# A change to a kernel

A Trainium2 kernel in Tile. Each change is traced through the code before it is run; then its result is given, and at the end why.

## The inputs

From the reference program:

~~~python
D_MODEL = 1024
BATCH = 1
SEQ = 256
DEPTH = 2
ATT_HEAD_DIM = 64
ATT_HEADS = D_MODEL // ATT_HEAD_DIM
ATT_WIDTH = ATT_HEADS * ATT_HEAD_DIM
ROT_DIM = ATT_HEAD_DIM // 4
ROPE_THETA = 500000.0
MOBA_BLOCK = 256
MOBA_TOPK = 3
MOBA_Q_CHUNK = 16
SSM_EXPAND = 2
D_INNER = SSM_EXPAND * D_MODEL
SSM_HEAD_DIM = 64
SSM_HEADS = D_INNER // SSM_HEAD_DIM
SSM_GROUPS = 8
SSM_STATE = 128
SSM_CONV = 4
SSM_CHUNK = 256
XBC_DIM = D_INNER + 2 * SSM_GROUPS * SSM_STATE
D_FF = 4 * D_MODEL
ALPHA = (2 * DEPTH) ** 0.25
BETA = (8 * DEPTH) ** -0.25
LN_EPS = 1e-5
RMS_EPS = 1e-5
IN_SPLITS = (ATT_WIDTH, ATT_WIDTH, ATT_WIDTH, D_INNER, XBC_DIM, SSM_HEADS, D_MODEL, D_MODEL)
IN_WIDTH = sum(IN_SPLITS)
kernel_name = 'moba_ssd_gated_hybrid_deepnorm'
_drawn_inputs = setup_inputs
def setup_inputs(seed: int = 0) -> dict:
    key = jax.random.key(seed)
    ks = jax.random.split(key, 20)
    f32 = jnp.float32
    def nrm(k, shape, scale):
        return jax.random.normal(k, shape, f32) * scale
    x = jax.random.normal(ks[0], (BATCH, SEQ, D_MODEL), f32)
    start = jax.random.randint(ks[1], (BATCH, 1), 0, 1024)
    positions = (start + jnp.arange(SEQ)[None, :]).astype(jnp.int32)
    ln1_g = 1.0 + nrm(ks[2], (DEPTH, D_MODEL), 0.02)
    ln1_b = nrm(ks[3], (DEPTH, D_MODEL), 0.02)
    w_in = nrm(ks[4], (DEPTH, D_MODEL, IN_WIDTH), D_MODEL ** -0.5)
    conv_w = nrm(ks[5], (DEPTH, SSM_CONV, XBC_DIM), SSM_CONV ** -0.5)
    conv_b = nrm(ks[6], (DEPTH, XBC_DIM), 0.01)
    u = jax.random.uniform(ks[7], (DEPTH, SSM_HEADS), f32)
    dt0 = jnp.exp(u * (math.log(0.1) - math.log(0.001)) + math.log(0.001))
    dt_bias = dt0 + jnp.log(-jnp.expm1(-dt0))
    a_log = jnp.log(jax.random.uniform(ks[8], (DEPTH, SSM_HEADS), f32, 1.0, 16.0))
    d_skip = 1.0 + nrm(ks[9], (DEPTH, SSM_HEADS), 0.1)
    ssm_norm_w = 1.0 + nrm(ks[10], (DEPTH, D_INNER), 0.02)
    w_attn_proj = nrm(ks[11], (DEPTH, ATT_WIDTH, D_MODEL), BETA * ATT_WIDTH ** -0.5)
    w_ssm_proj = nrm(ks[12], (DEPTH, D_INNER, D_MODEL), BETA * D_INNER ** -0.5)
    w_out = nrm(ks[13], (DEPTH, D_MODEL, D_MODEL), BETA * D_MODEL ** -0.5)
    ln2_g = 1.0 + nrm(ks[14], (DEPTH, D_MODEL), 0.02)
    ln2_b = nrm(ks[15], (DEPTH, D_MODEL), 0.02)
    w_up = nrm(ks[16], (DEPTH, D_MODEL, D_FF), D_MODEL ** -0.5)
    w_down = nrm(ks[17], (DEPTH, D_FF, D_MODEL), BETA * D_FF ** -0.5)
    return {'x': x, 'positions': positions, 'ln1_g': ln1_g, 'ln1_b': ln1_b, 'w_in': w_in,
            'conv_w': conv_w, 'conv_b': conv_b, 'dt_bias': dt_bias, 'a_log': a_log,
            'd_skip': d_skip, 'ssm_norm_w': ssm_norm_w, 'w_attn_proj': w_attn_proj,
            'w_ssm_proj': w_ssm_proj, 'w_out': w_out, 'ln2_g': ln2_g, 'ln2_b': ln2_b,
            'w_up': w_up, 'w_down': w_down}
def setup_inputs(seed=0):
    import zlib
    import numpy as np
    out = dict(_drawn_inputs(seed))
    spreads = {}
    factors = {'conv_b': 8.0, 'd_skip': 5.714, 'ssm_norm_w': 22.735, 'w_attn_proj': 3.102}
    for name, (base, spread) in spreads.items():
        noise = np.random.default_rng([zlib.crc32(name.encode()), seed]).standard_normal(out[name].shape)
        drawn = base * np.exp(spread * noise) if base else spread * noise
        out[name] = __import__('jax').numpy.asarray(drawn.astype(out[name].dtype))
    for name, factor in factors.items():
        out[name] = (out[name] * factor).astype(out[name].dtype)
    return out
~~~

## The kernel

This version passes the check below. Parts that the changes do not touch are left out, as marked.

~~~python
import math
from collections import defaultdict
from contextlib import ExitStack
import numpy as np
import concourse.bass as bass
import concourse.tile as tile
from concourse import mybir
from concourse._compat import with_exitstack
F32 = mybir.dt.float32
F32R = mybir.dt.float32r
I32 = mybir.dt.int32
AF = mybir.ActivationFunctionType
OP = mybir.AluOpType
D = 1024
S = 256
DEPTH = 2
ALPHA = float(np.float32((2 * DEPTH) ** 0.25))
EPS = 1e-5
# ... lines 19 to 36 stand in the diff
    rest = 2.0 * math.pi
    out = []
    for _ in range(n):
        if rest == 0.0:
            break
        e = math.floor(math.log2(abs(rest)))
        q = 2.0 ** (e - bits + 1)
        p = round(rest / q) * q
        out.append(p)
# ... lines 46 to 48 left out
def trunk(ctx: ExitStack, tc: tile.TileContext, x, xT, pos, w, pch, hp, lnp, out):
    nc = tc.nc
    PSUM = bass.MemoryType.PSUM
    consts = ctx.enter_context(tc.tile_pool(name="consts", bufs=1))
    sb = ctx.enter_context(tc.tile_pool(name="sb", bufs=1))
    ps = ctx.enter_context(tc.tile_pool(name="ps", bufs=1, space=PSUM))
    dram = ctx.enter_context(tc.tile_pool(name="dram", bufs=1, space=bass.MemoryType.DRAM))
    ctx.enter_context(tc.manual_schedule())
    slots = {}
# ... lines 58 to 61 left out
    W = {}
    def at(s, fn, *a, **k):
        steps[int(s)].append(lambda: fn(*a, **k))
    busy = set()
    def res(s):
        s = int(s)
        while s in busy:
            s += 1
        busy.add(s)
        return s
    def u_tile(name, dt=F32, shape=(128, 2, CHUNK)):
        return sb.tile(list(shape), dt, name=name, tag="u", bufs=U_BUFS)
    def new_acc(name):
        return ps.tile([128, CHUNK], F32, name=name, tag="acc", bufs=4)
    def new_yav(name):
        return ps.tile([128, CHUNK], F32, name=name, tag="yav", bufs=2)
    def new_tmp(name):
        return ps.tile([128, CHUNK], F32, name=name, tag="tmp", bufs=2)
    raws = {}
    def load_half(key):
        L, h = key
        raws[key] = u_tile(f"raw{L}_{h}", shape=(128, HALF))
        nc.sync.dma_start(out=raws[key], in_=w[L * HALVES + h])
    def high_half(key):
        L, h = key
        hi = u_tile(f"whi{L}_{h}", F32R, (128, HALF))
        nc.scalar.copy(out=hi, in_=raws[key])
        W[key] = hi
    def low_half(key):
        L, h = key
        lo = u_tile(f"wlo{L}_{h}", F32R, (128, HALF))
        nc.vector.tensor_tensor(out=lo, in0=raws.pop(key), in1=W[key].bitcast(F32), op=OP.subtract)
        W[key] = (W[key], lo)
    def need(L, h, s, early=None):
        low = s - LOW_AHEAD if early is None else early
        lows[low].append((L, h))
        highs[low - 2].append((L, h))
        loads[low - 2 - LOAD_AHEAD].append((L, h))
    def mm3(o, xh, xl, wh, wl, first, last):
        nc.tensor.matmul(o, xh, wh, start=first, stop=False)
        nc.tensor.matmul(o, xh, wl, start=False, stop=False)
        nc.tensor.matmul(o, xl, wh, start=False, stop=last)
    def cols(base, L, h0, src, alloc, nk=KD, outer_from=None, quiet=False):
        g = {}
        outer_from = nk if outer_from is None else outer_from
        def one(t, k):
            if "o" not in g:
                g["o"] = alloc()
            wh, wl = W[L, h0 + k // 2]
            c = (k % 2) * CHUNK
            xh, xl, kk = src(k)
            mm3(g["o"][t], xh[:, kk, t * 128:t * 128 + 128], xl[:, kk, t * 128:t * 128 + 128],
                wh[:, c:c + CHUNK], wl[:, c:c + CHUNK], k == 0, k == nk - 1)
        def slot(pairs):
            for t, k in pairs:
                one(t, k)
        s = base
        for k in range(0, outer_from):
            if k % 2 == 0:
                need(L, h0 + k // 2, s)
            slots[s] = (slot, [(0, k), (1, k)])
            s += 1
        for t in range(2):
            for k in range(outer_from, nk, 2):
                if t == 0:
                    need(L, h0 + k // 2, s, base - 12 + k if quiet else None)
                slots[s] = (slot, [(t, k), (t, k + 1)])
                s += 1
        return g
    def acc_pair(name):
        def f():
            f.tile = [new_acc(name + "a"), new_acc(name + "b")]
            return f.tile
        return f
    def yav_pair(name):
        return lambda: [new_yav(name + "a"), new_yav(name + "b")]
    def rows(base, L, h0, k0, accs, src, outer=False):
        def one(t, n, k):
            wh, wl = W[L, h0 + k - k0]
            xh, xl, kk = src(k)
            mm3(accs()[n, t], xh[:, kk, t * 128:t * 128 + 128], xl[:, kk, t * 128:t * 128 + 128],
                wh[:, n * CHUNK:n * CHUNK + CHUNK], wl[:, n * CHUNK:n * CHUNK + CHUNK], k == 0, k == KF - 1)
        def slot(todo):
            for a in todo:
                one(*a)
        if not outer:
            for i in range(4):
                need(L, h0 + i, base + 2 * i)
                for t in range(2):
                    slots[base + 2 * i + t] = (slot, [(t, 0, k0 + i), (t, 1, k0 + i)])
            return
        for i in range(4):
            need(L, h0 + i, base + i // 2)
        s = base
        for t in range(2):
            for n in range(2):
                for i in (0, 2):
                    slots[s] = (slot, [(t, n, k0 + i), (t, n, k0 + i + 1)])
                    s += 1
    ident = consts.tile([128, 128], F32, name="ident")
    nc.gpsimd.memset(ident, 0.0)
    nc.gpsimd.affine_select(out=ident, in_=ident, pattern=[[-1, 128]], compare_op=OP.not_equal,
# ... lines 164 to 171 stand in the diff
        for c in (0, 256):
            nc.gpsimd.affine_select(out=cmask[:, c:c + 128], in_=cmask[:, c:c + 128], pattern=[[1, 128]],
                                    compare_op=OP.is_ge, fill=0.0, base=0, channel_multiplier=-1)
# ... lines 175 to 180 stand in the diff
                sb.tile([128, KD, S], F32R, name=name + "l", tag="xl", bufs=1))
    X = {}
    X[0] = new_x("x0")
    xraw = {}
    def load_x(j):
        xraw[j] = u_tile(f"xraw{j}", shape=(128, 2, S))
        nc.sync.dma_start(out=xraw[j], in_=xT[:, 2 * j:2 * j + 2, :])
    def split_x(j):
        hi = X[0][0][:, 2 * j:2 * j + 2, :]
        nc.scalar.copy(out=hi, in_=xraw[j])
        nc.vector.tensor_tensor(out=X[0][1][:, 2 * j:2 * j + 2, :], in0=xraw[j], in1=hi.bitcast(F32),
                                op=OP.subtract)
    def load_x_tok():
        nc.gpsimd.dma_start(out=x_tok, in_=x.rearrange("(t p) d -> p t d", p=128))
    cos2 = consts.tile([128, 2, 16], F32, name="cos2")
    sin2 = consts.tile([128, 2, 16], F32, name="sin2")
    def rope_tables():
        posi = consts.tile([128, 2], I32, name="posi")
        nc.gpsimd.dma_start(out=posi, in_=pos)
        posf = consts.tile([128, 2], F32, name="posf")
# ... lines 201 to 222 left out
    def split_psum(s, hi, lo, src):
        nc.scalar.copy(out=hi, in_=src)
        if s is None:
            nc.vector.tensor_tensor(out=lo, in0=src, in1=hi.bitcast(F32), op=OP.subtract)
            return
        at(s, lambda: nc.vector.tensor_tensor(out=lo, in0=src, in1=hi.bitcast(F32), op=OP.subtract))
    def new_T(name):
        return (u_tile(name + "h", F32R, (128, 4, S)), u_tile(name + "l", F32R, (128, 4, S)))
    def transpose_half(s, dst, src, t, j, name):
        tp = new_tmp(name).rearrange("p (k s) -> p k s", k=4)
        for k in range(4):
            nc.tensor.transpose(tp[:, k, :], src[:, k * 128:k * 128 + 128], ident)
        split_psum(s, dst[0][:, j:j + 4, t * 128:t * 128 + 128], dst[1][:, j:j + 4, t * 128:t * 128 + 128], tp)
    def transpose_pair(src, c, name):
        tp = new_tmp(name).rearrange("p (k s) -> p k s", k=2)
        for k in range(2):
            for t in range(2):
                nc.tensor.transpose(tp[:, k, t * 128:t * 128 + 128],
                                    src[:, t, c + k * 128:c + k * 128 + 128], ident)
        return tp
    def rstd_of(dst, src, n):
        nc.gpsimd.tensor_tensor(out=dst, in0=src, in1=mhalf[:, 0:n], op=OP.pow)
    class Norm:
# ... lines 246 to 248 left out
        def part(self, t, n):
# ... lines 250 to 252 left out
            xs = x_tok[:, t, n * CHUNK:n * CHUNK + CHUNK]
# ... lines 254 to 256 left out
        def scale(self, t):
# ... lines 258 to 261 left out
            for n in range(2):
                xs = x_tok[:, t, n * CHUNK:n * CHUNK + CHUNK]
                nc.vector.scalar_tensor_tensor(out=xs, in0=xs, scalar=mv[:, 0:1], in1=gb[n][:, 0, :],
                                               op0=OP.subtract, op1=OP.mult)
                nc.vector.scalar_tensor_tensor(out=xs, in0=xs, scalar=mv[:, 3:4], in1=gb[n][:, 1, :],
                                               op0=OP.mult, op1=OP.add)
                if self.final:
                    eng = nc.sync if n == 0 else nc.scalar
                    eng.dma_start(out=out[t * 128:t * 128 + 128, n * CHUNK:n * CHUNK + CHUNK], in_=xs)
        def turn(self, t, n):
            transpose_half(None, X[self.xn], x_tok[:, t, n * CHUNK:n * CHUNK + CHUNK], t, 4 * n,
                           f"{self.name}x{t}{n}")
    def load_ln(dst, L, which):
        for n in range(2):
            g = u_tile(f"ln{L}{which}{n}")
            for j in range(2):
                nc.gpsimd.dma_start(out=g[:, j, :], in_=_bcast_rows(
                    lnp, ((L * 2 + which) * 2 + j) * D + n * CHUNK, CHUNK))
            dst.append(g)
    def plan_layer(L):
        B = L * SLOTS
        P = {}
# ... lines 284 to 302 stand in the diff
            gemm_ct(P["dtp"][:, 0:S], 4, half)
        def dt_evac():
            P["dtc"] = sb.tile([32, S], F32, name=f"dtc{L}", tag="csT", bufs=2)
            nc.scalar.copy(out=P["dtc"], in_=P["dtp"][0:32, 0:S])
        def dt_tok():
            dtp = new_tmp(f"dtt{L}")
            for t in range(2):
                nc.tensor.transpose(dtp[:, t * 32:t * 32 + 32], P["dtc"][:, t * 128:t * 128 + 128],
                                    ident[0:32, 0:32])
            P["dtp"] = dtp
        def dt_softplus():
            hpt, dtp = P["hp"], P["dtp"]
            aneg = sb.tile([128, 32], F32, name=f"aneg{L}", tag="aneg", bufs=1)
            dt = sb.tile([128, 2, 32], F32, name=f"dt{L}", tag="dt", bufs=2)
            dw = sb.tile([128, 4, 64], F32, name=f"dw{L}", tag="dw", bufs=1)
            P["dt"] = dt
            dt2 = dt.rearrange("p t h -> p (t h)")
            nc.vector.tensor_tensor(out=dt, in0=dtp[:, 0:64].rearrange("p (t h) -> p t h", t=2),
                                    in1=hpt[:, 0, :].unsqueeze(1).to_broadcast([128, 2, 32]), op=OP.add)
            nc.vector.scalar_tensor_tensor(out=dw[:, 0, :], in0=dt2, scalar=-1.0, in1=dt2, op0=OP.mult, op1=OP.min)
# ... lines 323 to 339 left out
        def dt_sums():
# ... lines 341 to 347 left out
            P["csd"] = dram.tile([32, S], F32, name=f"csd{L}", tag="csd", bufs=2)
# ... lines 349 to 358 left out
        for half in range(2):
# ... lines 360 to 367 left out
        cacc, c4s = {}, {}
# ... lines 369 to 372 left out
        def conv_taps(i, first):
            if i % 4 == 0 and first:
                c4s[i // 4] = u_tile(f"cv{L}_{i // 4}", shape=(128, 4, S))
            pc, c, o = P["pc"], c4s[i // 4][:, i % 4, :], cacc[i][:, 0:S]
# ... lines 377 to 386 left out
        xs_t, cbm = {}, {}
        def xs_turn(b, t):
            if t == 0:
                xs_t[b] = u_tile(f"xs{L}{b}")
            tp = new_tmp(f"xtp{L}{b}{t}")
            for i in range(4):
                nc.tensor.transpose(tp[:, i * 128:i * 128 + 128], c4s[b][:, i, t * 128:t * 128 + 128], ident)
            nc.scalar.copy(out=xs_t[b][:, t, :], in_=tp)
        def cb_make(g):
            c4 = c4s[4 + g // 2]
            bt, ct = c4[:, 2 * (g % 2), :], c4[:, 2 * (g % 2) + 1, :]
            cp = new_tmp(f"cbp{L}{g}")
            nc.tensor.matmul(cp[:, 0:256], bt[:, 0:128], ct, start=True, stop=True)
            nc.tensor.matmul(cp[:, 256:384], bt[:, 128:256], ct[:, 128:256], start=True, stop=True)
            cbm[g] = sb.tile([128, 384], F32, name=f"cb{L}{g}", tag="cb", bufs=8)
            nc.vector.tensor_tensor(out=cbm[g], in0=cp[:, 0:384], in1=cmask, op=OP.mult)
        for i in range(32):
            need(L, 5 + i, XB + 2 * i)
            for half in range(2):
                slots[XB + 2 * i + half] = (conv_slot, i, half)
            at(XB + 2 * i + 2, conv_taps, i, True)
            at(XB + 2 * i + 3, conv_taps, i, False)
        for b in range(8):
            r = XB + 8 * b + 8
            at(r + 3, conv_silu, b)
            for j in range(2):
# ... lines 413 to 429 stand in the diff
            for t in range(2):
                nc.scalar.copy(out=tk[:, t, :], in_=f.tile[t])
        def qk_rope(which, c):
            tk = T[which + "s", c]
            rt = sb.tile([128, 2, 8, 16], F32, name=f"{which}r{L}{c}", tag="rope", bufs=1)
            t4 = tk.rearrange("p t (h d) -> p t h d", h=8)
            for o in range(2):
                nc.vector.tensor_tensor(
                    out=rt[:, :, :, 8 * o:8 * o + 8], in0=t4[:, :, :, 8 - 8 * o:16 - 8 * o],
                    in1=sin2[:, :, 8 * o:8 * o + 8].unsqueeze(2).to_broadcast([128, 2, 8, 8]), op=OP.mult)
            a = t4[:, :, :, 0:16]
            nc.vector.tensor_tensor(out=a, in0=a, in1=cos2.unsqueeze(2).to_broadcast([128, 2, 8, 16]), op=OP.mult)
            nc.vector.tensor_tensor(out=a, in0=a, in1=rt, op=OP.add)
        def qk_turn(which, c, j):
            if j == 0:
                T[which, c] = u_tile(f"{which}T{L}{c}", shape=(128, 4, S))
            tp = transpose_pair(T[which + "s", c], 256 * j, f"{which}tp{L}{c}{j}")
            eng = nc.scalar.copy if j == 0 else nc.vector.tensor_copy
            eng(out=T[which, c][:, 2 * j:2 * j + 2, :], in_=tp)
        def v_evac(c, f):
            T["v", c] = u_tile(f"v{L}{c}")
            for t in range(2):
# ... lines 452 to 535 stand in the diff
            E["pb", p] = sb.tile([128, 2, S], F32, name=f"pb{L}_{p}", tag="pb", bufs=3)
            nc.sync.dma_start(out=E["pb", p].rearrange("p i s -> p (i s)"),
                              in_=P["csd"][2 * p:2 * p + 2, :].rearrange("h s -> (h s)").partition_broadcast(128))
        def ss_seg(p):
            pb = E.pop(("pb", p))
            e = sb.tile([128, 2, 384], F32, name=f"ev{L}_{p}", tag="e3", bufs=2)
            cst = P["cst"]
            for i in range(2):
                h = 2 * p + i
                for t in range(2):
                    nc.vector.tensor_scalar(out=e[:, i, 256 * t:256 + 128 * t], in0=pb[:, i, 128 * t:256],
                                            scalar1=cst[:, t, h:h + 1], scalar2=0.0,
                                            op0=OP.subtract, op1=OP.min)
            E[p] = e
        def ss_exp(p):
            nc.scalar.activation(E[p], E[p], AF.Exp)
        def ss_mask(p):
            e, dt, cb = E[p], P["dt"], cbm[p // 2]
            for i in range(2):
                h = 2 * p + i
                for t in range(2):
                    r = slice(256 * t, 256 + 128 * t)
                    nc.vector.scalar_tensor_tensor(out=e[:, i, r], in0=e[:, i, r], scalar=dt[:, t, h:h + 1],
                                                   in1=cb[:, r], op0=OP.mult, op1=OP.mult)
# ... lines 560 to 622 stand in the diff
            at(s, ss_seg, p)
            at(s + 1, ss_exp, p)
            at(s + 3, ss_mask, p)
# ... lines 626 to 679 stand in the diff
            f = acc_pair(f"acc_o{L}{n}")
            fo.append(f)
            cols(B + 226 + 8 * n, L, 113 + 4 * n, lambda k: (*mT[k // 4], k % 4), f, outer_from=0)
        nm1 = Norm(f"la{L}", lambda n, t: fo[n].tile[t], lambda: gb1, 2 * L + 1, False)
        def new_x_at(i):
            X[i] = new_x(f"x{i}")
        at(B + 230, new_x_at, 2 * L + 1)
        at(B + 231, nm1.part, 0, 0)
        at(B + 234, nm1.part, 1, 0)
        for t in range(2):
            e = B + 238 + 4 * t
            at(e, nm1.part, t, 1)
            at(e, nm1.scale, t)
            at(e + 3, nm1.turn, t, 0)
            at(e + 4, nm1.turn, t, 1)
            busy.update((e + 3, e + 4))
        M = B + 242
        hT, hr = {}, {}
        msrc = lambda k: (X[2 * L + 1][0], X[2 * L + 1][1], k)
        def up_relu(c, t, o):
            if t == 0:
                hr[c] = u_tile(f"rl{L}{c}")
            nc.scalar.activation(hr[c][:, t, :], o, AF.Relu)
        def up_square(c, t):
            r = hr[c][:, t, :]
            nc.vector.tensor_tensor(out=r, in0=r, in1=r, op=OP.mult)
        def up_turn(s, t):
            if t == 0:
                hT[0] = new_T(f"hT{L}0")
            transpose_half(s, hT[0], hr[0][:, t, :], t, 0, f"hTt{L}{t}")
        g = cols(M, L, 121, msrc, yav_pair(f"up{L}0"), outer_from=0, quiet=True)
        for t in range(2):
            at(M + 8 + t, lambda t=t: up_relu(0, t, g["o"][t]))
            at(M + 10 + t, up_square, 0, t)
            r = res(M + 12 + t)
            at(r, up_turn, r + 1, t)
        ub = {}
        def up_slot(c, i, half):
# ... lines 718 to 724 stand in the diff
            nc.scalar.copy(out=hT[c][0][:, 2 * j:2 * j + 2, :], in_=hr[c][:, j, :].rearrange("p (k s) -> p k s", k=2))
        def up_low(c, j):
            nc.vector.tensor_tensor(out=hT[c][1][:, 2 * j:2 * j + 2, :],
                                    in0=hr[c][:, j, :].rearrange("p (k s) -> p k s", k=2),
                                    in1=hT[c][0][:, 2 * j:2 * j + 2, :].bitcast(F32), op=OP.subtract)
        for c in range(1, 8):
            base = M + 8 + 16 * (c - 1)
            for i in range(4):
                need(L, 125 + 8 * (c - 1) + i, base + 2 * i)
                for half in range(2):
                    slots[base + 2 * i + half] = (up_slot, c, i, half)
            for j in range(2):
                e = base + 4 + 4 * j
# ... lines 738 to 771 left out
    for L in range(DEPTH):
# ... lines 773 to 782 left out
    for d in (highs, lows):
        first = d.pop(-3)
        for j, key in enumerate(first):
            d[-3 + j].insert(0, key)
    for s in range(START, DEPTH * SLOTS + 10):
# ... lines 788 to 794 left out
            load_half(key)
        if s in slots:
            fn, *a = slots[s]
            fn(*a)
def _cols(m, c0, n):
    kb = m.shape[0] // 256
    a = m[:, c0:c0 + n * CHUNK].reshape(kb, 2, 128, n, CHUNK)
    return a.transpose(3, 0, 2, 1, 4).reshape(n * kb, 128, HALF)
# ... lines 803 to 809 stand in the diff
    X = 5120
    order = [128 * i for i in range(16)]
    for g in range(8):
# ... lines 813 to 831 stand in the diff
        for c in range(7):
            halves.append(_tiles(up, [(c + 1) * CHUNK + 128 * i for i in range(4)]))
            halves.append(down[4 * c:4 * c + 4])
# ... lines 835 to 842 stand in the diff
        "x": x,
        "xT": x.T.reshape(KD, 128, S).transpose(1, 0, 2),
        "pos": f["positions"].reshape(2, 128).T,
        "w": np.concatenate(halves, axis=0),
        "pch": np.stack(pch),
        "hp": np.stack(hp),
        "lnp": np.stack(lnp),
    }
def kernel(**inputs):
# ... lines 852 to 855 left out
    for name, a in _layout(inputs).items():
        a = np.ascontiguousarray(a)
        arrays[f"in_{name}_dram"] = a
        args.append(nc.dram_tensor(f"in_{name}_dram", a.shape, mybir.dt.from_np(a.dtype), kind="ExternalInput").ap())
    args.append(nc.dram_tensor("out_0_dram", (S, D), F32, kind="ExternalOutput").ap())
# ... lines 861 to 864 left out
~~~

## The check

Each version is built for the chip and then run in the instruction-level simulator with its race detector on. The run must end, and the outputs must be finite and agree with the reference within bounds. A version can fail by a data race, a semaphore race, a deadlock, NaN or inf, wrong values, a read of memory that it has not written, or a refusal by the build. The simulator fills memory that was never written with NaN and refuses most reads of bytes that still belong to an earlier tile. Tile gives a tile its slot at its first write; tiles of one tag take their slots in the order in which the code first writes them, while other ready work may be reordered; a deadlock over slots is found when the kernel is built. The race detector takes semaphore waits and drains, with what follows from them, as order. Queue order serves between TensorE's matmuls and transposes, except in the row-tile case below; on another engine it does not order a compute instruction's write after an earlier compute instruction's read, whatever the distance. It also counts as data races, when nothing orders them, two engines on one PSUM bank and 32-partition quadrant, reads included; two matmuls from different row tiles of one tiling mode into one bank and quadrant; and two Pool instructions in which different Q7 cores both read or both write the same 16 partitions, the cores being counted from each operand's start partition. A wait on an engine's compute instruction covers its earlier compute instructions. Most reads of SBUF or PSUM bytes last written under another tensor's name are refused, padding included.

## Change 1, to the kernel above

~~~diff
--- before.py
+++ after.py
@@ -19,18 +19,18 @@
 NEG = -1.0e30
 KD = D // 128
 CHUNK = 512
-NP = 32 * 5 + 16
+NP = 32 * 5 + 16 + 16
 HALVES = 185
 HALF = 1024
 KF = 32
 SLOTS = 370
-U_BUFS = 33
+U_BUFS = 31
 Y_BUFS = 4
 LOAD_AHEAD = 8
 LOW_AHEAD = 4
 START = -10
-AT0, AT_STRIDE = 102, 4.4
-SS0, SS_STRIDE = 80, 7.0
+AT0 = (95, 106, 117, 128, 139, 149, 159, 168)
+SS0, SS_STRIDE = 72, 6.9
 def _bcast_rows(ap, offset, n):
     return bass.AP(tensor=ap.tensor, offset=ap.offset + offset, ap=[[0, 128], [1, n]])
 def _two_pi_pieces(n, bits):
@@ -164,8 +164,8 @@
                             fill=1.0, base=0, channel_multiplier=1)
     cmask = consts.tile([128, 384], F32, name="cmask")
     amask = consts.tile([128, 384], F32, name="amask")
-    mhalf = consts.tile([128, 8], F32, name="mhalf")
-    junk = consts.tile([128, 256], F32, name="junk")
+    mhalf = consts.tile([128, S], F32, name="mhalf")
+    ones = consts.tile([128, 128], F32R, name="ones")
     def late_consts():
         nc.gpsimd.memset(cmask, 1.0)
         nc.gpsimd.memset(amask, 0.0)
@@ -175,6 +175,7 @@
             nc.gpsimd.affine_select(out=amask[:, c:c + 128], in_=amask[:, c:c + 128], pattern=[[-1, 128]],
                                     compare_op=OP.is_ge, fill=NEG, base=0, channel_multiplier=1)
         nc.gpsimd.memset(mhalf, -0.5)
+        nc.vector.tensor_scalar(out=ones, in0=mhalf[:, 0:128], scalar1=-2.0, scalar2=None, op0=OP.mult)
     x_tok = consts.tile([128, 2, D], F32, name="x_tok")
     def new_x(name):
         return (sb.tile([128, KD, S], F32R, name=name + "h", tag="xh", bufs=1),
@@ -284,19 +285,22 @@
         def load_params():
             P["pc"] = sb.tile([128, NP], F32, name=f"pc{L}", tag="pc", bufs=2)
             nc.gpsimd.dma_start(out=P["pc"], in_=pch[L])
-            P["hp"] = sb.tile([128, 3, 32], F32, name=f"hpt{L}", tag="hpt", bufs=2)
-            nc.gpsimd.dma_start(out=P["hp"], in_=bass.AP(tensor=hp.tensor, offset=hp.offset + L * 96,
-                                                         ap=[[0, 128], [32, 3], [1, 32]]))
+            P["hp"] = sb.tile([128, 2, 32], F32, name=f"hpt{L}", tag="hpt", bufs=2)
+            nc.gpsimd.dma_start(out=P["hp"], in_=bass.AP(tensor=hp.tensor, offset=hp.offset + L * 64,
+                                                         ap=[[0, 128], [32, 2], [1, 32]]))
         at(B - 40 if L else START, load_params)
         xsrc = lambda k: (X[2 * L][0], X[2 * L][1], k)
-        def gemm_ct(o, h, half, xs=None):
+        def gemm_ct(o, h, half, src=None, k0=None, nh=1):
             wh, wl = W[L, h]
-            xh, xl = xs or X[2 * L]
-            for k in range(4 * half, 4 * half + 4):
-                a, b = wh[:, k * 128:k * 128 + 128], wl[:, k * 128:k * 128 + 128]
-                nc.tensor.matmul(o, a, xh[:, k, :], start=(k == 0), stop=False)
-                nc.tensor.matmul(o, a, xl[:, k, :], start=False, stop=False)
-                nc.tensor.matmul(o, b, xh[:, k, :], start=False, stop=(k == KD - 1))
+            src = src or xsrc
+            k0 = 4 * half if k0 is None else k0
+            for i in range(4):
+                k, c = k0 + i, (4 * half + i) * 128
+                xh, xl, kk = src(k)
+                a, b = wh[:, c:c + 128], wl[:, c:c + 128]
+                nc.tensor.matmul(o, a, xh[:, kk, :], start=(k == 0), stop=False)
+                nc.tensor.matmul(o, a, xl[:, kk, :], start=False, stop=False)
+                nc.tensor.matmul(o, b, xh[:, kk, :], start=False, stop=(k == 8 * nh - 1))
         def dt_slot(half):
             if half == 0:
                 P["dtp"] = new_acc(f"dtp{L}")
@@ -413,17 +417,7 @@
                 if b < 4:
                     at(res(r + 6 + j), xs_turn, b, j)
                 else:
-                    at(res(r + 5 + j), cb_make, 2 * (b - 4) + j)
-        zs = {}
-        def z_evac(c, f):
-            zs[c] = u_tile(f"z{L}{c}")
-            for t in range(2):
-                nc.scalar.activation(zs[c][:, t, :], f.tile[t], AF.Silu)
-        for c in range(4):
-            base, h0 = ((B, 0), (B + 122, 61), (B + 130, 65), (B + 138, 69))[c]
-            f = acc_pair(f"acc_z{L}{c}")
-            cols(base, L, h0, xsrc, f, outer_from=0 if (c == 0 and L) else None, quiet=True)
-            at(base + 8, z_evac, c, f)
+                    at(res(r + 6 + j), cb_make, 2 * (b - 4) + j)
         T = {}
         def qk_evac(which, c, f):
             tk = T[which + "s", c] = u_tile(f"{which}s{L}{c}")
@@ -452,84 +446,110 @@
                 nc.scalar.copy(out=T["v", c][:, t, :], in_=f.tile[t])
         for c in range(2):
             for i, which in enumerate("qkv"):
-                base = B + 74 + 24 * c + 8 * i
+                j = 3 * c + i
+                base = B + 74 + 8 * (j - 1) if j else B
                 f = acc_pair(f"acc_{which}{L}{c}")
-                cols(base, L, 37 + 12 * c + 4 * i, xsrc, f)
+                cols(base, L, 37 + 4 * (j - 1) if j else 0, xsrc, f,
+                     outer_from=0 if (j == 0 and L) else None, quiet=True)
                 if which == "v":
                     at(base + 8, v_evac, c, f)
                 else:
+                    late = 14 if (j == 0 and not L) else 0
                     at(base + 8, qk_evac, which, c, f)
-                    at(base + 9, qk_rope, which, c)
-                    at(res(base + 11), qk_turn, which, c, 0)
-                    at(res(base + 12), qk_turn, which, c, 1)
+                    at(base + 9 + late, qk_rope, which, c)
+                    at(res(base + 13 + late), qk_turn, which, c, 0)
+                    at(res(base + 14 + late), qk_turn, which, c, 1)
+        def ct_bank(base, h0, c0, c1, name, src, nh=1):
+            g = {}
+            def slot(c, half):
+                if c == c0 and half == 0:
+                    g["o"] = new_acc(f"acc_{name}{L}_{c}")
+                o = g["o"][:, (c - c0) * S:(c - c0) * S + S]
+                gemm_ct(o, h0 + nh * c + half // 2, half % 2, src, 4 * half, nh)
+            for c in range(c0, c1):
+                for half in range(2 * nh):
+                    s = base + 2 * nh * c + half
+                    if half % 2 == 0:
+                        need(L, h0 + nh * c + half // 2, s)
+                    slots[s] = (slot, c, half)
+            return g
+        zs, ga, gs = {}, {}, {}
+        def act_evac(d, b, banks, func, name):
+            d[b] = u_tile(f"{name}{L}{b}", shape=(128, 4, S))
+            for j in range(2):
+                nc.scalar.activation(d[b][:, 2 * j:2 * j + 2, :].rearrange("p k s -> p (k s)"), banks[j]["o"], func)
+        for d, name, base, h0, n, func in ((zs, "z", B + 114, 57, 4, AF.Silu), (ga, "ga", B + 146, 73, 2, AF.Sigmoid),
+                                           (gs, "gs", B + 162, 81, 2, AF.Sigmoid)):
+            for b in range(n):
+                banks = [ct_bank(base, h0, 4 * b + 2 * j, 4 * b + 2 * j + 2, name, None) for j in range(2)]
+                at(base + 8 * b + 8, act_evac, d, b, banks, func, name)
         G = {}
         attT = {}
         def at_scores(h):
-            g = h // 4
-            if h % 4 == 0:
-                G[g] = dict(rs=sb.tile([128, 2, 4], F32, name=f"rs{L}{g}", tag="rs", bufs=2),
-                            nm=sb.tile([128, 2, 4], F32, name=f"nm{L}{g}", tag="nm", bufs=2))
             c, p0, hh = h // 8, 64 * (h % 2), h % 8
             qh, kh = T["q", c][p0:p0 + 64, hh // 2, :], T["k", c][p0:p0 + 64, hh // 2, :]
             sp = new_tmp(f"sp{L}_{h}")
             nc.tensor.matmul(sp[:, 0:128], qh[:, 0:128], kh[:, 0:128], start=True, stop=True)
             nc.tensor.matmul(sp[:, 128:384], qh[:, 128:256], kh, start=True, stop=True)
-            e = sb.tile([128, 384], F32, name=f"pe{L}_{h}", tag="e15", bufs=2)
-            j = h % 4
+            e = sb.tile([128, 384], F32, name=f"pe{L}_{h}", tag="e15", bufs=3)
+            nm = sb.tile([128, 6], F32, name=f"nm{L}_{h}", tag="nm", bufs=3)
             for t, (a, b) in enumerate(((0, 128), (128, 384))):
                 nc.vector.tensor_tensor_reduce(out=e[:, a:b], in0=sp[:, a:b], in1=amask[:, a:b], scale=-0.125,
-                                               scalar=3.0e38, op0=OP.add, op1=OP.min,
-                                               accum_out=G[g]["nm"][:, t, j:j + 1])
-            G[g]["e", j] = e
+                                               scalar=3.0e38, op0=OP.add, op1=OP.min, accum_out=nm[:, t:t + 1])
+            G["e", h], G["nm", h] = e, nm
         def at_exp(h):
-            g, j = h // 4, h % 4
-            e = G[g]["e", j]
+            e, nm = G["e", h], G["nm", h]
             for t, (a, b) in enumerate(((0, 128), (128, 384))):
-                nc.scalar.activation(e[:, a:b], e[:, a:b], AF.Exp, scale=-1.0, bias=G[g]["nm"][:, t, j:j + 1],
-                                     accum_out=G[g]["rs"][:, t, j:j + 1])
+                nc.scalar.activation(e[:, a:b], e[:, a:b], AF.Exp, scale=-1.0, bias=nm[:, t:t + 1],
+                                     accum_out=nm[:, 2 + t:3 + t])
+        def at_norm(h):
+            e, nm = G["e", h], G.pop(("nm", h))
+            nc.vector.reciprocal(out=nm[:, 4:6], in_=nm[:, 2:4])
+            for t, (a, b) in enumerate(((0, 128), (128, 384))):
+                nc.vector.tensor_scalar(out=e[:, a:b], in0=e[:, a:b], scalar1=nm[:, 4 + t:5 + t], scalar2=None,
+                                        op0=OP.mult)
         def at_turn(h):
-            g, j = h // 4, h % 4
-            e = G[g].pop(("e", j))
+            e = G.pop(("e", h))
             tp = new_tmp(f"pt{L}_{h}")
             for i in range(3):
                 nc.tensor.transpose(tp[:, i * 128:i * 128 + 128], e[:, i * 128:i * 128 + 128], ident)
             pt = sb.tile([128, 384], F32, name=f"pts{L}_{h}", tag="pt", bufs=2)
             nc.scalar.copy(out=pt, in_=tp[:, 0:384])
-            G[g]["pt", j] = pt
-        def at_av(h):
-            g, j = h // 4, h % 4
-            if j == 0:
-                G[g]["av"] = new_yav(f"av{L}{g}").rearrange("p (t d) -> p t d", t=2)
-            av, pt, v = G[g]["av"], G[g].pop(("pt", j)), T["v", h // 8]
-            o, hs = slice(j * 64, j * 64 + 64), slice((h % 8) * 64, (h % 8) * 64 + 64)
-            nc.tensor.matmul(av[:, 0, o], pt[:, 0:128], v[:, 0, hs], start=True, stop=True)
-            nc.tensor.matmul(av[:, 1, o], pt[:, 128:256], v[:, 0, hs], start=True, stop=False)
-            nc.tensor.matmul(av[:, 1, o], pt[:, 256:384], v[:, 1, hs], start=False, stop=True)
-        def at_norm(g):
-            ri = sb.tile([128, 2, 4], F32, name=f"ri{L}{g}", tag="ri", bufs=2)
-            nc.vector.reciprocal(out=ri, in_=G[g]["rs"])
-            a = sb.tile([128, 2, 256], F32, name=f"at{L}{g}", tag="y", bufs=Y_BUFS)
-            nc.vector.tensor_tensor(out=a.rearrange("p t (h d) -> p t h d", h=4),
-                                    in0=G[g]["av"].rearrange("p t (h d) -> p t h d", h=4),
-                                    in1=ri.unsqueeze(3).to_broadcast([128, 2, 4, 64]), op=OP.mult)
-            G[g]["a"] = a
+            G["pt", h] = pt
+        def at_av(p):
+            g = p // 2
+            if p % 2 == 0:
+                G["av", g] = new_yav(f"av{L}{g}").rearrange("p (k s) -> p k s", k=2)
+            av = G["av", g][:, p % 2, :]
+            for t, (a, b) in enumerate(((0, 256), (256, 384))):
+                for i in range(2):
+                    h = 2 * p + i
+                    hs = slice((h % 8) * 64, (h % 8) * 64 + 64)
+                    nc.tensor.matmul(av[64 * i:64 * i + 64, 128 * t:256], T["v", h // 8][:, t, hs],
+                                     G["pt", h][:, a:b], start=(t == 0), stop=(t == 1))
+            for i in range(2):
+                G.pop(("pt", 2 * p + i))
         def at_out(s, g):
             if g % 2 == 0:
                 attT[g // 2] = new_T(f"attT{L}{g // 2}")
-            tp = transpose_pair(G[g]["a"], 0, f"attp{L}{g}")
             r = slice(2 * (g % 2), 2 * (g % 2) + 2)
-            split_psum(s, attT[g // 2][0][:, r, :], attT[g // 2][1][:, r, :], tp)
-        for h in range(16):
-            s = res(B + AT0 + AT_STRIDE * h)
-            at(s, at_scores, h)
-            at(s + 1, at_exp, h)
-            s = res(s + 3)
-            at(s, at_turn, h)
-            at(s + 2, at_av, h)
-            if h % 4 == 3:
-                at(s + 3, at_norm, h // 4)
-                s = res(s + 5)
-                at(s, at_out, s + 1, h // 4)
+            split_psum(s, attT[g // 2][0][:, r, :], attT[g // 2][1][:, r, :], G.pop(("av", g)))
+        for p in range(8):
+            s = B + AT0[p]
+            for h in (2 * p, 2 * p + 1):
+                s = res(s)
+                at(s, at_scores, h)
+                at(s + 1, at_exp, h)
+                at(s + 2, at_norm, h)
+                s += 1
+            s += 1
+            for h in (2 * p, 2 * p + 1):
+                s = res(s)
+                at(s, at_turn, h)
+                s += 1
+            at(s + 1, at_av, p)
+            if p % 2 == 1:
+                at(s + 2, at_out, s + 3, p // 2)
         E = {}
         yT = {}
         def ss_load(p):
@@ -560,63 +580,65 @@
         def ss_y(p):
             g = p // 2
             if p % 2 == 0:
-                E["yp", g] = new_yav(f"yp{L}{g}").rearrange("p (t d) -> p t d", t=2)
-            yp, e, xt = E["yp", g], E.pop(p), xs_t[p // 4]
-            for i in range(2):
-                o = slice((2 * (p % 2) + i) * 64, (2 * (p % 2) + i) * 64 + 64)
-                hs = slice((2 * (p % 4) + i) * 64, (2 * (p % 4) + i) * 64 + 64)
-                nc.tensor.matmul(yp[:, 0, o], e[:, i, 0:128], xt[:, 0, hs], start=True, stop=True)
-                nc.tensor.matmul(yp[:, 1, o], e[:, i, 128:256], xt[:, 0, hs], start=True, stop=False)
-                nc.tensor.matmul(yp[:, 1, o], e[:, i, 256:384], xt[:, 1, hs], start=False, stop=True)
-        def ss_skip(g):
-            y = sb.tile([128, 2, 256], F32, name=f"y{L}{g}", tag="y", bufs=Y_BUFS)
-            o = 256 * (g % 2)
-            nc.vector.tensor_tensor(out=y.rearrange("p t (h d) -> p t h d", h=4),
-                                    in0=xs_t[g // 2][:, :, o:o + 256].rearrange("p t (h d) -> p t h d", h=4),
-                                    in1=P["hp"][:, 2, 4 * g:4 * g + 4].unsqueeze(1).unsqueeze(3)
-                                    .to_broadcast([128, 2, 4, 64]), op=OP.mult)
+                E["yp", g] = new_yav(f"yp{L}{g}").rearrange("p (k s) -> p k s", k=2)
+            yp, e, xt = E["yp", g][:, p % 2, :], E.pop(p), xs_t[p // 4]
+            for t in range(2):
+                for i in range(2):
+                    hs = slice((2 * (p % 4) + i) * 64, (2 * (p % 4) + i) * 64 + 64)
+                    nc.tensor.matmul(yp[64 * i:64 * i + 64, 128 * t:256], xt[:, t, hs],
+                                     e[:, i, 256 * t:256 + 128 * t], start=(t == 0), stop=(t == 1))
+        def ss_sum(g):
+            y = sb.tile([128, 2, S], F32, name=f"y{L}{g}", tag="y", bufs=Y_BUFS)
+            yp = E.pop(("yp", g))
+            for k in range(2):
+                ct = 2 * g + k
+                nc.vector.scalar_tensor_tensor(out=y[:, k, :], in0=c4s[ct // 4][:, ct % 4, :],
+                                               scalar=P["pc"][:, 176 + ct:177 + ct], in1=yp[:, k, :],
+                                               op0=OP.mult, op1=OP.add)
             E["y", g] = y
-        def ss_sum(g):
-            y = E["y", g]
-            nc.vector.tensor_tensor(out=y, in0=E["yp", g], in1=y, op=OP.add)
         def ss_gate(g):
             y = E["y", g]
-            o = 256 * (g % 2)
-            nc.vector.tensor_tensor(out=y, in0=y, in1=zs[g // 2][:, :, o:o + 256], op=OP.mult)
+            k = 2 * (g % 2)
+            nc.vector.tensor_tensor(out=y, in0=y, in1=zs[g // 2][:, k:k + 2, :], op=OP.mult)
         def ss_square(g):
-            y = E["y", g]
-            sq = sb.tile([128, 2, 2], F32, name=f"sq{L}{g}", tag="sq", bufs=2)
-            for t in range(2):
-                nc.scalar.activation(junk, y[:, t, :], AF.Square, accum_out=sq[:, 0, t:t + 1])
-            E["sq", g] = sq
-        def ss_norm(g):
-            y, sq = E["y", g], E["sq", g]
-            nc.vector.tensor_scalar(out=sq[:, 0, :], in0=sq[:, 0, :], scalar1=1.0 / 256.0, scalar2=EPS,
-                                    op0=OP.mult, op1=OP.add)
-            rstd_of(sq[:, 1, :], sq[:, 0, :], 2)
+            E["sq", g] = sb.tile([128, 2, S], F32, name=f"sq{L}{g}", tag="sq", bufs=1)
+            nc.scalar.activation(E["sq", g], E["y", g], AF.Square)
+        def ss_add(g):
+            sq = E["sq", g]
+            nc.vector.tensor_tensor(out=sq[:, 0, :], in0=sq[:, 0, :], in1=sq[:, 1, :], op=OP.add)
+        def ss_sq_high(g):
+            E["sh", g] = sb.tile([128, 2, S], F32R, name=f"sh{L}{g}", tag="sh", bufs=1)
+            nc.scalar.copy(out=E["sh", g][:, 0, :], in_=E["sq", g][:, 0, :])
+        def ss_sq_low(g):
+            sh = E["sh", g]
+            nc.vector.tensor_tensor(out=sh[:, 1, :], in0=E.pop(("sq", g))[:, 0, :], in1=sh[:, 0, :].bitcast(F32),
+                                    op=OP.subtract)
+        def ss_mean(g):
+            tp = new_tmp(f"sqp{L}{g}")
+            sh = E.pop(("sh", g))
+            for j in range(2):
+                nc.tensor.matmul(tp[:, 0:S], ones, sh[:, j, :], start=(j == 0), stop=(j == 1))
+            r = sb.tile([128, S], F32, name=f"rs{L}{g}", tag="rs", bufs=1)
+            nc.vector.tensor_scalar(out=r, in0=tp[:, 0:S], scalar1=1.0 / 256.0, scalar2=EPS, op0=OP.mult, op1=OP.add)
+            rstd_of(r, r, S)
+            E["rs", g] = r
         def ss_scale(g):
-            y, sq = E["y", g], E["sq", g]
-            for t in range(2):
-                nc.vector.tensor_scalar(out=y[:, t, :], in0=y[:, t, :], scalar1=sq[:, 1, t:t + 1], scalar2=None,
-                                        op0=OP.mult)
-        def ss_out(g):
+            y, r = E["y", g], E.pop(("rs", g))
+            for k in range(2):
+                ct = 2 * g + k
+                nc.vector.scalar_tensor_tensor(out=y[:, k, :], in0=y[:, k, :],
+                                               scalar=P["pc"][:, 160 + ct:161 + ct], in1=r,
+                                               op0=OP.mult, op1=OP.mult)
+        def ss_high(g):
             if g % 2 == 0:
                 yT[g // 2] = new_T(f"yT{L}{g // 2}")
-            tp = transpose_pair(E["y", g], 0, f"yTt{L}{g}")
-            hi, lo = yT[g // 2]
-            for k in range(2):
-                kk = 2 * (g % 2) + k
-                wn = P["pc"][:, 160 + 2 * g + k:161 + 2 * g + k]
-                nc.scalar.activation(hi[:, kk, :], tp[:, k, :], AF.Copy, scale=wn)
-            E["tp", g] = tp
+            k = 2 * (g % 2)
+            nc.scalar.copy(out=yT[g // 2][0][:, k:k + 2, :], in_=E["y", g])
         def ss_low(g):
-            tp = E["tp", g]
-            hi, lo = yT[g // 2]
-            for k in range(2):
-                kk = 2 * (g % 2) + k
-                wn = P["pc"][:, 160 + 2 * g + k:161 + 2 * g + k]
-                nc.vector.scalar_tensor_tensor(out=lo[:, kk, :], in0=tp[:, k, :], scalar=wn,
-                                               in1=hi[:, kk, :].bitcast(F32), op0=OP.mult, op1=OP.subtract)
+            k = 2 * (g % 2)
+            hi, lo = (a[:, k:k + 2, :] for a in yT[g // 2])
+            nc.vector.tensor_tensor(out=lo, in0=E.pop(("y", g)), in1=hi.bitcast(F32), op=OP.subtract)
+        free = 0
         for p in range(16):
             s = int(B + SS0 + SS_STRIDE * p)
             at(s - 12, ss_load, p)
@@ -626,54 +648,40 @@
             at(s + 5, ss_y, p)
             if p % 2 == 1:
                 g = p // 2
-                zr = B + (8, 130, 138, 146)[g // 2] + 2
-                at(s + 4, ss_skip, g)
                 at(s + 6, ss_sum, g)
-                s = max(s + 7, zr)
-                at(s, ss_gate, g)
-                at(s + 1, ss_square, g)
-                at(s + 2, ss_norm, g)
-                at(s + 4, ss_scale, g)
-                s = res(s + 6)
-                at(s, ss_out, g)
-                at(s + 1, ss_low, g)
-        ga, gs, mT = {}, {}, {}
+                s = free = max(s + 7, B + 114 + 8 * (g // 2) + 10, free + 6)
+                for i, step in enumerate((ss_gate, ss_square, ss_add, ss_sq_high, ss_sq_low)):
+                    at(s + i, step, g)
+                s = res(s + 5)
+                at(s, ss_mean, g)
+                at(s + 2, ss_scale, g)
+                at(s + 3, ss_high, g)
+                at(s + 4, ss_low, g)
+        mT, mb = {}, {}
         gb1, gb2 = [], []
-        def gate_evac(d, n, f, name):
-            d[n] = u_tile(f"{name}{L}{n}")
-            for t in range(2):
-                nc.scalar.activation(d[n][:, t, :], f.tile[t], AF.Sigmoid)
-        for d, name, base, h0 in ((ga, "ga", B + 146, 73), (gs, "gs", B + 162, 81)):
-            for n in range(2):
-                f = acc_pair(f"acc_{name}{L}{n}")
-                cols(base + 8 * n, L, h0 + 4 * n, xsrc, f)
-                at(base + 8 * n + 8, gate_evac, d, n, f, name)
-        def ap_evac(n, f):
-            for t in range(2):
-                nc.vector.tensor_tensor(out=ga[n][:, t, :], in0=f.tile[t], in1=ga[n][:, t, :], op=OP.mult)
-        for n in range(2):
-            f = acc_pair(f"acc_ap{L}{n}")
-            cols(B + 178 + 8 * n, L, 89 + 4 * n, lambda k: (*attT[k // 4], k % 4), f)
-            at(B + 186 + 8 * n, ap_evac, n, f)
-        def merge(n, t, f):
-            if n not in mT:
-                mT[n] = new_T(f"mT{L}{n}")
-            m = gs[n][:, t, :]
-            nc.vector.tensor_tensor(out=m, in0=f.tile[t], in1=m, op=OP.mult)
-            nc.vector.tensor_tensor(out=m, in0=m, in1=ga[n][:, t, :], op=OP.add)
-        def merge_turn(s, n, t):
-            transpose_half(s, mT[n], gs[n][:, t, :], t, 0, f"mtp{L}{t}{n}")
-        for n in range(2):
-            f = acc_pair(f"acc_sp{L}{n}")
-            base = B + 194 + 16 * n
-            cols(base, L, 97 + 8 * n, lambda k: (*yT[k // 4], k % 4), f, nk=16,
-                 outer_from=8 if n else None)
-            for t in range(2):
-                r = base + 16 + t * 2 if n == 0 else base + 12 + 4 * t
-                at(r, merge, n, t, f)
-                r = r + 2
-                busy.add(r)
-                at(r, merge_turn, r, n, t)
+        def ap_evac(c, g):
+            a = ga[c // 4][:, c % 4:c % 4 + 2, :].rearrange("p k s -> p (k s)")
+            nc.vector.tensor_tensor(out=a, in0=g["o"], in1=a, op=OP.mult)
+        for c in range(0, 8, 2):
+            g = ct_bank(B + 178, 89, c, c + 2, "ap", lambda k: (*attT[k // 4], k % 4))
+            at(B + 178 + 2 * c + 4, ap_evac, c, g)
+        def merge(c, g):
+            m = gs[c // 4][:, c % 4, :]
+            nc.vector.tensor_tensor(out=m, in0=g["o"][:, 0:S], in1=m, op=OP.mult)
+            nc.vector.tensor_tensor(out=m, in0=m, in1=ga[c // 4][:, c % 4, :], op=OP.add)
+        def merge_high(c):
+            if c % 4 == 0:
+                mT[c // 4] = new_T(f"mT{L}{c // 4}")
+            nc.scalar.copy(out=mT[c // 4][0][:, c % 4, :], in_=gs[c // 4][:, c % 4, :])
+        def merge_low(c):
+            hi, lo = (a[:, c % 4, :] for a in mT[c // 4])
+            nc.vector.tensor_tensor(out=lo, in0=gs[c // 4][:, c % 4, :], in1=hi.bitcast(F32), op=OP.subtract)
+        for c in range(8):
+            g = ct_bank(B + 194, 97, c, c + 1, "sp", lambda k: (*yT[k // 4], k % 4), nh=2)
+            r = B + 194 + 4 * c + 4
+            at(r, merge, c, g)
+            at(r + (c < 7), merge_high, c)
+            at(r + 1 + (c < 7), merge_low, c)
         at(B + 202, load_ln, gb1, L, 0)
         fo = []
         for n in range(2):
@@ -718,7 +726,7 @@
             if half == 0 and i % 2 == 0:
                 ub[c, i // 2] = new_yav(f"up{L}{c}{i}")
             o = ub[c, i // 2][:, (i % 2) * S:(i % 2) * S + S]
-            gemm_ct(o, 125 + 8 * (c - 1) + i, half, X[2 * L + 1])
+            gemm_ct(o, 125 + 8 * (c - 1) + i, half, msrc)
         def up_high(c, j):
             if j == 0:
                 hT[c] = new_T(f"hT{L}{c}")
@@ -803,7 +811,8 @@
 def _rows(m):
     return m.reshape(-1, 128, D)
 def _tiles(m, starts):
-    return np.stack([m[:, a:a + 128].reshape(KD, 128, 128).transpose(1, 0, 2).reshape(128, HALF) for a in starts])
+    out = [m[:, a:a + 128].reshape(-1, KD, 128, 128).transpose(0, 2, 1, 3).reshape(-1, 128, HALF) for a in starts]
+    return np.concatenate(out)
 def _layout(inputs):
     f = {k: np.asarray(v) for k, v in inputs.items()}
     halves, pch, hp, lnp = [], [], [], []
@@ -813,19 +822,17 @@
         order += [2048 + 128 * g, 3072 + 128 * g]
     for L in range(DEPTH):
         wi = f["w_in"][L]
-        halves.append(_cols(wi, 3072, 1))
+        halves.append(_cols(wi, 0, 1))
         wdt = np.zeros((D, 128), wi.dtype)
         wdt[:, 0:32] = wi[:, 9216:9248]
         halves.append(_tiles(wdt, [0]))
-        halves.append(_tiles(wi, [X + o for o in order]))
-        for c in range(2):
-            for s in range(3):
-                halves.append(_cols(wi, s * D + c * CHUNK, 1))
-        halves.append(_cols(wi, 3072 + CHUNK, 3))
-        halves.append(_cols(wi, 9248, 2))
-        halves.append(_cols(wi, 10272, 2))
-        halves.append(_cols(f["w_attn_proj"][L], 0, 2))
-        halves.append(_cols(f["w_ssm_proj"][L], 0, 2))
+        halves.append(_tiles(wi[:, X:], order))
+        for o in (1024, 2048, 512, 1536, 2560):
+            halves.append(_cols(wi, o, 1))
+        halves.append(_tiles(wi, range(3072, 5120, 128)))
+        halves.append(_tiles(wi, range(9248, 11296, 128)))
+        halves.append(_tiles(f["w_attn_proj"][L], range(0, D, 128)))
+        halves.append(_tiles(f["w_ssm_proj"][L], range(0, D, 128)))
         halves.append(_cols(f["w_out"][L], 0, 2))
         up, down = f["w_up"][L], _rows(f["w_down"][L])
         halves.append(_cols(up, 0, 1))
@@ -835,8 +842,9 @@
         halves.append(down[28:32])
         cw = np.concatenate([f["conv_w"][L], f["conv_b"][L][None]], axis=0).T
         cp = np.stack([cw[o:o + 128] for o in order], axis=1).reshape(128, 160)
-        pch.append(np.concatenate([cp, f["ssm_norm_w"][L].reshape(16, 128).T], axis=1))
-        hp.append(np.stack([f["dt_bias"][L], f["a_log"][L], f["d_skip"][L]]))
+        pch.append(np.concatenate([cp, f["ssm_norm_w"][L].reshape(16, 128).T,
+                                   np.repeat(f["d_skip"][L], 64).reshape(16, 128).T], axis=1))
+        hp.append(np.stack([f["dt_bias"][L], f["a_log"][L]]))
         lnp.append(np.stack([f["ln1_g"][L], f["ln1_b"][L], f["ln2_g"][L], f["ln2_b"][L]]))
     x = f["x"].reshape(S, D)
     return {
~~~

### Trace

1. Hunks in order.
 - Constants: `NP` 176→192, `U_BUFS` 33→31, `AT0` a tuple, `SS0, SS_STRIDE = 72, 6.9`.
 - `mhalf` becomes [128,256], `ones` (F32R) replaces `junk`.
 - `hpt` has two rows; `gemm_ct` takes `src, k0, nh`.
 - `cb_make` one slot later; the old z columns go.
 - q0 moves to B, the other q/k/v to B+74..113; `ct_bank` produces z, ga, gs channel-major in tag acc.
 - Attention: `at_norm` before the transpose, `at_av` in 64-partition halves of a yav bank, tags e15/nm 3, pt 2.
 - SSM: `ss_y` channel-major, `ss_sum` with `c4s`, new tags sq, sh, rs (1 each), `ss_mean` in tmp.
 - Merge and projections channel-major; `up_slot` passes `msrc`; layouts follow.

2. Weight indices. Per layer: 4 (q0), 1 (dt), 32 conv (5..36), 5×4 (37..56), z 16 (57..72), gates 16 (73..88), ap 8 (89..96), sp 16 (97..112), out from 113. These match `37 + 4 * (j - 1)`, 57, 73, 81, 89, 97, 113. Column starts 1024, 2048, 512, 1536, 2560 are k0, v0, q1, k1, v1, the order of j=1..5. `_tiles` on a 2048-row matrix yields two halves per start, [2,128,1024], matching `h0 + nh * c + half // 2`. For sp c=0 half 3: half index 1, `half % 2` = 1, k0=12, weight columns 512..1023, k=12..15, stop at 15. Correct.

3. Parameters. `pc` columns 160..175 hold the norm weight, 176..191 `d_skip` repeated by 64. ct=15 reads column 191 of 192. `hp` offset `L * 64` matches two rows. The one reader of row 2 (`ss_skip`) is gone.

4. `ones`: `mhalf` is memset to -0.5 and `scalar1=-2.0` gives 1.0, written as F32R by VectorE under its own name. `late_consts` has its call in left-out lines; the earlier version's masks in `cb_make` already needed it near slot 55, while `ones` is first read at about 130. `rstd_of(r, r, S)` uses 256 columns of `mhalf`, all memset, SBUF only, so legal on GpSimd.

5. `at_av` written-bits. Does the second start destroy the first sum? For p even: t=0 writes partitions 0:64 then 64:128, columns 0:256, start=True; t=1 adds in columns 128:256. The Trainium skill's PSUM page says `first_mm` clears the bank only on the quadrants written, so i=1 (quadrants 2,3) leaves i=0 (quadrants 0,1) intact. For p odd, start clears bits, not data, of the finished p-even group. Both halves have K=128, so they are column tiles of the same row tile, which the skill permits in one bank. `pt` blocks are (k0,q0),(k0,q1),(k1,q1), so `pt[:, 0:256]` and `[256:384]` fit outputs 0:256 and 128:256.

6. `ss_y` has the same form: `e[:, i, 0:256]` and `[256:384]` hold source token by target. `ss_sum` takes `yp` as its only PSUM input and `c4s` from SBUF. `c4s` holds the post-silu channels that `xs_turn` also reads. z tile ct=2g lies at `zs[g // 2]`, index `2 * (g % 2)`. Correct.

7. Group norm. g covers channels 2g,2g+1, 256 in all. `ss_add` adds the two, high and low parts are F32R, and `ones` sums 128 partitions onto every output partition; times 1/256 plus EPS, power -0.5. Mean and weight agree with the old formula. `ss_mean` runs later than `ss_sq_low` by one slot, and Tile orders RAW.

8. Order of single-buffer tags. Gate slots: g0 124, g1 130, g2 136, g3 142, g4 148, g5 154, g6 168, g7 182. Means after `res` (attention occupies 128,129,131,132,139,140,142,143,149,150,152,153,159,160,…): 130, 135, 141, 147, 154, 161, 173, 187, allowing for no other reservations. `sh` of g1 is first written at 133, after mean 130; g6 at 171, after 161. rs: scale of g5 at 163, next write 173. Tag y: at 126 g0..g3 hold four; g0's last read is `ss_low` at 134, and g4 first writes at 140. No cycle.

9. yav, two banks. yp g: 77–84, 90–98, 104–112, 118–126, 132–140, 146–153, 159–167, 173–181. av: 101–114, 123–136, 145–157, 165–176. At most one of each at a time, so two suffice.

10. Tag acc: a z block holds two banks to `base + 8 * b + 8`, while the next block opens its first bank in that slot after the steps. Four suffice. `merge` at 198+4c follows that tile's last slot 197+4c.

11. Tag u, the sharpest question: do 31 slots suffice when `c4s` now lives to `ss_sum`? Weights at one half per two slots: raw 5, hi 4, lo 3, so 12. At slot 178: c4s[3] (to 181), xs[3] (to 180), zs[3] (to 182), attT 4, yT 8 (yT[3] from 176), ga 2, gs 2: 19. Total 31, exactly. At 162: c4s, xs, qT1, kT1, v1, zs3, ga 2, attT 4, yT 6 = 18, plus 12 = 30.

12. Later peak, slot 222: yT 8, ga 1, gs 1, mT 4, gb1 2 = 16. Weights before the loads: hi 222,224,226,227,228; lo 222,224,226; raw 227,228,229,234,235; and the quiet up load from `base - 12 + k` issued at 220: 14. That is 30, and slot 222 adds two loads, 32 in all. Does this close a cycle? The last load waits on a slot. The matmuls of slot 222 read yT[0] and half 222, all already written, and their completion frees yT[0]'s two tiles. They need nothing allocated later; the waiting load is on the sync queue. So it is a stall, not a cycle. At 223: yT 6, ga 1, gs 1, mT 4, gb1 2 = 14, weights 16, up raws 2 = 32; again slot 223 uses written tiles and frees yT[1] and half 222. No cycle found.

13. Early q0. In layer 0 the rope runs at 9+14=23 and turns at 27,28. Does `cos2` exist by then? The slot of `rope_tables` is left out; this remains open. Layer 1 has had the tables long before. `ss_load` at 60 rather than 68 reads `csd`, whose step slot is also left out, though the dt slots precede the conv. Scores p0 at 95 follow kT0 at 87,88; p4 at 139 follows kT1 at 111,112; av p0 at 101 follows v0 at 90.

14. End of merge. c=7: `merge` and `merge_high` at 226, `merge_low` at 227; w_out reads k=6,7 at 229. yT[3]'s low for g7 at 191 precedes slot 197; attT's last low at 176 precedes 178. `at_out` pops av, whose tile stays held by the queued subtract.

15. Space: u −8192; `junk` −1024, `mhalf` +992, `ones` +512, e15 +1536, sq, sh and rs +5120 minus small old tiles. The net is about −1 KiB, so the build still fits.

16. Weighing. Layouts, written-bits, bank counts and tag orders close. The riskiest new access is the u tag at 222–223 with 32 wanted of 31, closed by the slot's own matmuls on already written yT tiles. The left-out `rope_tables` slot and unseen conv temporaries leave some risk of an early read or a cycle. The forecast is a pass.

Verdict before the run: it passes the check (chance of passing: 77 in 100).

### Result

The version passed the check.

## Why change 1 passed

A near version deadlocked:

~~~text
DeadlockException: Deadlock detected!
Tile sq01_2450 (needed by I-2451, InstActivation from kernel.py::605) is waiting for a slot of tag 'sq' of pool 'sb' (bufs=1); all of that tag's slots are held by sq00_2448.
If the tiles on a line above must be live at the same time, raise bufs= for their tag or give some of them another tag.
  line 868, in kernel: with tile.TileContext(nc) as tc:
~~~

From that version to this one:

~~~diff
--- before.py
+++ after.py
@@ -639,4 +639,5 @@
             hi, lo = (a[:, k:k + 2, :] for a in yT[g // 2])
             nc.vector.tensor_tensor(out=lo, in0=E.pop(("y", g)), in1=hi.bitcast(F32), op=OP.subtract)
+        free = 0
         for p in range(16):
             s = int(B + SS0 + SS_STRIDE * p)
@@ -649,5 +650,5 @@
                 g = p // 2
                 at(s + 6, ss_sum, g)
-                s = max(s + 7, B + 114 + 8 * (g // 2) + 10)
+                s = free = max(s + 7, B + 114 + 8 * (g // 2) + 10, free + 6)
                 for i, step in enumerate((ss_gate, ss_square, ss_add, ss_sq_high, ss_sq_low)):
                     at(s + i, step, g)
~~~

The easiest place to break was tag `sq`, which has `bufs=1`. Groups 0 and 1 both finish early (`s + 7` is 85 and 99), and z block 0 pins both to `B + 114 + 8 * (g // 2) + 10`, slot 124.

Without `free + 6` both gates fall in slot 124 and both `ss_square` calls in slot 125. The square of group 1 then needs the only slot while `sq00` still has its reads ahead. Its reader `ss_sq_high` is a later instruction on the same ScalarE, and `ss_sq_low` needs that result, so `sq00` is never released. The message names exactly this: `sq01_2450`, needed by `InstActivation`, with the slot held by `sq00_2448`. That the ScalarE order closes the circle is likely; the message names no queue.

`s = free = max(s + 7, B + 114 + 8 * (g // 2) + 10, free + 6)` puts the gates at 124, 130, 136, 142, 148, 154, 168 and 182. `sq00` is last read at 128 and `sq01` first written at 131; `sh` and `rs` are spaced likewise. The deciding rule, that on an engine kept in written order by `manual_schedule` a one-buffer tag's next first write must not stand ahead of the old tile's last reader where that reader is, or needs, a later instruction on the same engine, comes from the code and the message.

On a chip. No chip run of this version is shown, and a pass in the simulator leaves that open.

The trace in hindsight. Step 8 decided it: its gate slots, recounted, are right and contain the `free + 6` spacing. Yet it tests `sh`, `rs` and `y`, leaves `sq` unstated, and never quotes the `free` line; the missing check is last read 128 against next write 131.

Step 7 is false in "runs later than `ss_sq_low` by one slot": group 0 has 128 and 130, two slots, and group 5 has 158 and 161, three. The order still holds. Step 1 is false in calling `sq` and `rs` new tags: both stood in the kernel before with `bufs=2`, and the change enlarges their tiles and cuts each to `bufs=1`; only `sh` is new. That cut is what makes `sq` able to deadlock.

Step 12's count of 32 for 31 slots recounts correctly, and the pass agrees that it makes no cycle. Steps 4, 10 and 13 leaned on left-out lines (`late_consts`, the order inside a slot, `rope_tables`, the `csd` step); the pass settles those doubts for the simulator.

To carry over. When a change spreads pipeline steps over numbered slots with `bufs=1` tags, check, for groups that a shared lower bound such as a late gate pushes together, that each tile's last read precedes the next tile's first write on the in-order engine.
